# A change to a kernel

A Trainium2 kernel in Tile. Each change is traced through the code before it is run; then its result is given, and at the end why.

## The inputs

From the reference program:

~~~python
D_MODEL = 1024
BATCH = 1
SEQ = 512
DEPTH = 2
CHUNK = 64
Q_BLOCK = 128
HEAD_DIM = 64
D_MIX = D_MODEL
A_HEADS = 6
A_LEFT_CHUNKS = 8
A_REL_MAX = 128
A_NUM_REL = CHUNK + A_REL_MAX
B_HEADS = 5
IDX_HEADS = 8
IDX_DIM = 32
TOPK_MAX = 256
C_HEADS = 5
C_Q_RANK = 384
C_KV_RANK = 256
C_NOPE = 64
C_ROPE = 32
C_V = 64
D_FF = 2816
ROPE_THETA = 10000.0
EPS = 1e-6
NEG = -1e30
A_W = A_HEADS * HEAD_DIM
B_W = B_HEADS * HEAD_DIM
C_W = C_HEADS * C_V
IN_SIZES = (A_W, A_W, A_W, B_W, B_W, B_W, IDX_HEADS * IDX_DIM, IDX_DIM, IDX_HEADS,
            C_Q_RANK, C_KV_RANK, C_ROPE)
D_IN = 3 * A_W + 3 * B_W + IDX_HEADS * IDX_DIM + IDX_DIM + IDX_HEADS + C_Q_RANK + C_KV_RANK + C_ROPE
DEPTH_2 = 1
N_MEM = 256
FOX_HEADS = D_MODEL // HEAD_DIM
FOX_W = FOX_HEADS * HEAD_DIM
SB_HEADS = D_MODEL // HEAD_DIM
SB_W = SB_HEADS * HEAD_DIM
LRU_W = D_MODEL
LRU_BLOCKS = D_MODEL // HEAD_DIM
LRU_BW = LRU_W // LRU_BLOCKS
LRU_CONV = 4
LRU_C = 8.0
MEM_HEADS = 4
MEM_W = MEM_HEADS * MEM_HD
def setup_inputs(seed=0):
    out = dict(first_inputs(seed))
    for name, value in second_inputs(seed + 1).items():
        if name != "x":
            out[name + "_2"] = value
    return out
def setup_inputs(seed=0):
    import zlib
    import numpy as np
    out = dict(_drawn_inputs(seed))
    spreads = {}
    factors = {'ffn1_norm': 3.017,
     'mix_norm': 2.918,
     'a_rel_bias': 4.658,
     'c_q_norm': 8.0,
     'c_kv_norm': 8.0,
     'ffn2_norm': 3.848,
     'attn_norm_g_2': 6.161,
     'mem_norm_g_2': 8.0,
     'fox_q_norm_g_2': 8.0,
     'fox_k_norm_g_2': 8.0,
     'lru_conv_b_2': 4.781,
     'lru_b_a_2': 46.94,
     'lru_b_x_2': 40.879,
     'mem_q_norm_g_2': 8.0,
     'mem_k_norm_g_2': 8.0,
     'b_gate_2': 29.943,
     'ffn_norm_g_2': 14.202,
     'ffn_conv_b_2': 40.447}
    for name, (base, spread) in spreads.items():
        noise = np.random.default_rng([zlib.crc32(name.encode()), seed]).standard_normal(out[name].shape)
        drawn = base * np.exp(spread * noise) if base else spread * noise
        out[name] = __import__('jax').numpy.asarray(drawn.astype(out[name].dtype))
    for name, factor in factors.items():
        out[name] = (out[name] * factor).astype(out[name].dtype)
    return out
~~~

## The kernel

This version passes the check below. Parts that the changes do not touch are left out, as marked.

~~~python
import numpy as np
from contextlib import ExitStack
import concourse.bass as bass
import concourse.tile as tile
from concourse import mybir
import concourse._compat as _compat
def _warn_once_fixed(msg, *args, **kwargs):
    pass
_compat.warn_once_per_call_stack = _warn_once_fixed
_compat.log.warn_once_per_call_stack = _warn_once_fixed
FT = mybir.dt.float32
FR = mybir.dt.float32r
AF = mybir.ActivationFunctionType
OP = mybir.AluOpType
P = 128
S = 512
D = 1024
KD = 8
DFF = 2816
NF = 22
HALVES = ((0, 12), (12, 22))
DEPTH = 2
NEG = -1e30
EPS = 1e-6
A_H, B_H, C_H = 6, 5, 5
OFF = (0, 128, 384, 768)
SLOTS = {"hs": 8, "ys": 8, "qk": 4, "v": 4, "pt": 6}
PRM = {}
NPRM = 0
def _prm(name, n):
    global NPRM
    PRM[name] = NPRM
    NPRM += n
for _l in range(DEPTH):
    _prm(f"ffn1_{_l}", 8)
    _prm(f"mix_{_l}", 8)
    _prm(f"ffn2_{_l}", 8)
    _prm(f"cq_{_l}", 3)
    _prm(f"ckv_{_l}", 2)
_prm("final", 8)
for _n, _c in (("attn2", 8), ("memn", 8), ("ffnn2", 8), ("fqg", 1), ("fkg", 1), ("cw", 32), ("cb", 8), ("ba", 8),
               ("bx", 8), ("lam", 8), ("mqg", 2), ("mkg", 2), ("bg", 32), ("fcw", 66), ("fcb", 22), ("bf", 1)):
    _prm(_n, _c)
def _cols(W, cols):
    K = W.shape[0]
    return W[:, cols].reshape(K // P, P, len(cols)).transpose(1, 0, 2).reshape(P, -1)
def _tiles(W, n=P):
    K, N = W.shape
    return np.ascontiguousarray(
        W.reshape(K // P, P, N // n, n).transpose(2, 1, 0, 3).reshape(N // n, P, K // P * n))
def _down(W):
    out = []
    for a, b in HALVES:
        g = (b - a) // 2
        h = W[a * P:b * P].reshape(2, g, P, 8, P).transpose(3, 0, 2, 1, 4).reshape(16, P, g * P)
        out.append(np.ascontiguousarray(h))
    return out
def _rot_table(dim, rows):
    inv = (np.float32(10000.0) ** (-np.arange(0, dim, 2, dtype=np.float32) / np.float32(dim))).astype(np.float32)
    ang = (np.arange(S, dtype=np.float32)[None, :] * inv[:, None]).astype(np.float32)
    c, s = np.cos(ang).astype(np.float32), np.sin(ang).astype(np.float32)
    c = np.concatenate([c, c], 0)
    s = np.concatenate([-s, s], 0)
    r = rows // dim
    return np.tile(c, (r, 1)), np.tile(s, (r, 1))
def layout(i):
# ... lines 67 to 77 left out
    for n in ("fox_q_norm_g", "fox_k_norm_g"):
        pc.append(np.tile(j[n], 2)[:, None])
# ... lines 80 to 89 left out
    at = {"fq": 0, "fk": 1024, "fv": 2048, "ff": 3072, "lx": 3088, "lg": 4112, "sq": 5136, "sk": 6160, "sv": 7184,
          "mq": 8208}
# ... lines 92 to 112 left out
    for l in range(DEPTH):
# ... lines 114 to 139 left out
        o[f"wo_{l}"] = _tiles(i["w_out"][l])
        rel = np.clip(ar(P)[:, None] + 384 - ar(S)[None, :], -63, 128) + 63
        o[f"rel_{l}"] = np.ascontiguousarray(i["a_rel_bias"][l][:, rel])
    cb, sb = _rot_table(64, P)
# ... lines 144 to 148 left out
    fold[0:32] = np.tile(e, (1, 4))
    fold[32:64] = np.tile(e, (1, 4))
# ... lines 151 to 154 left out
class Build:
    def __init__(self, ctx, tc, I):
        self.tc, self.nc, self.I = tc, tc.nc, I
        nc = self.nc
        e = ctx.enter_context
        self.hlp = e(tc.tile_pool(name="hlp", bufs=1))
        self.wp = e(tc.tile_pool(name="wp", bufs=3))
        self.xp = e(tc.tile_pool(name="xp", bufs=1))
        self.fp = e(tc.tile_pool(name="fp", bufs=7))
        self.sp = e(tc.tile_pool(name="sp", bufs=2))
        self.cp = e(tc.tile_pool(name="cp", bufs=1))
        self.np_ = e(tc.tile_pool(name="np_", bufs=1))
        self.tp = e(tc.tile_pool(name="tp", bufs=12))
        self.pp = e(tc.tile_pool(name="pp", bufs=8, space=bass.MemoryType.PSUM))
        self.dp = e(tc.tile_pool(name="dp", bufs=1, space=bass.MemoryType.DRAM))
        self.prm = self.cp.tile([P, NPRM], FT, name="prm")
        nc.sync.dma_start(self.prm, I["prm"])
        self.cst = self.cp.tile([P, 2 * P], FT, name="cst")
        nc.sync.dma_start(self.cst, I["cst"])
        self.ident = self.cst[:, :P]
        self.ones = self.cp.tile([P, 1], FT, name="ones")
        nc.vector.memset(self.ones, 1.0)
        self.x = []
        self.wc = 0
        self.pend = []
    def hl(self, tag):
        return self.hlp.tile([P, 2, S], FR, name=tag, bufs=SLOTS[tag])
    def f(self):
        return self.fp.tile([P, S], FT, name="f")
    def mx(self):
        return self.xp.tile([P, S], FT, name="x", bufs=8)
    def ps(self):
        return self.pp.tile([P, S], FT, name="ps")
    def tiny(self, n=1):
        t = self.tp.tile([P, 8], FT, name="tiny")
        return t[:, :n]
    def g(self, name, k=0):
        c = PRM[name] + k
        return self.prm[:, c:c + 1]
    def load_x(self):
        for k in range(KD):
            t = self.mx()
            self.nc.sync.dma_start(t, self.I["xT"][k])
            self.x.append(t)
    def weights(self, ap, n):
        nc = self.nc
        raw = self.wp.tile([P, 1024], FT, name="raw", bufs=2)
        h = self.wp.tile([P, 1024], FR, name="wh", bufs=4)
        lo = self.wp.tile([P, 1024], FR, name="wl", bufs=4)
        nc.sync.dma_start(raw[:, :n], ap)
        nc.scalar.activation(h[:, :n], raw[:, :n], AF.Copy)
        self.wc += 1
        e = nc.vector if self.wc % 2 else nc.gpsimd
        e.tensor_sub(lo[:, :n], raw[:, :n], h[:, :n].bitcast(FT))
        return h, lo
    def split(self, dst, src, rows=slice(0, P), cols=slice(0, S), eng=None):
        nc = self.nc
        nc.scalar.activation(dst[rows, 0, cols], src, AF.Copy)
        (eng or nc.vector).tensor_sub(dst[rows, 1, cols], src, dst[rows, 0, cols].bitcast(FT))
    def mm3(self, out, wh, wl, xh, xl, start, stop):
        mm = self.nc.tensor.matmul
        mm(out, wh, xh, start=start, stop=False)
        mm(out, wh, xl, start=False, stop=False)
        mm(out, wl, xh, start=False, stop=stop)
    def proj(self, out, w, hs, off=0, m=P, stride=None, start=True, stop=True):
        wh, wl = w
        stride = stride or m
        n = len(hs)
        for k, h in enumerate(hs):
            c = slice(k * stride + off, k * stride + off + m)
            self.mm3(out, wh[:, c], wl[:, c], h[:, 0, :], h[:, 1, :], start and k == 0, stop and k == n - 1)
    def rstd(self, xs, d):
        nc = self.nc
        acc = None
        for k, x in enumerate(xs):
            q = self.f()
            nc.scalar.activation(q, x, AF.Square)
            if acc is None:
                acc = q
            else:
                nc.gpsimd.tensor_add(acc, acc, q)
        pt = self.ps()
        for t in range(4):
            nc.tensor.matmul(pt[:, t:t + 1], acc[:, t * P:(t + 1) * P], self.ones[:, 0:1], start=True, stop=True)
        m, y = self.tiny(4), self.np_.tile([P, 4], FT, name="rc", bufs=3)
        nc.vector.tensor_scalar(m, pt[:, 0:4], 1.0 / d, EPS, op0=OP.mult, op1=OP.add)
        self.rsqrt(y, m, 4)
        pb = self.ps()
        for t in range(4):
            nc.tensor.transpose(pb[:, t * P:(t + 1) * P], y[:, t:t + 1].to_broadcast([P, P]), self.ident)
        rb = self.np_.tile([P, S], FT, name="rb", bufs=2)
        nc.scalar.activation(rb, pb, AF.Copy)
        return rb, y
    def rsqrt(self, y, m, n):
        nc = self.nc
        e = self.tiny(n)
        nc.vector.memset(e, -0.5)
        nc.gpsimd.tensor_tensor(y, m, e, op=OP.pow)
        t = self.tiny(n)
        for _ in range(1):
            nc.vector.tensor_mul(t, y, y)
            nc.vector.tensor_mul(t, t, m)
            nc.vector.tensor_scalar(t, t, -0.5, 1.5, op0=OP.mult, op1=OP.add)
            nc.vector.tensor_mul(y, y, t)
    def scaled(self, x, g, tag="hs"):
        nc = self.nc
        t = self.hl(tag)
        nc.scalar.activation(t[:, 0, :], x, AF.Copy, scale=g)
        nc.vector.scalar_tensor_tensor(t[:, 1, :], x, g, t[:, 0, :].bitcast(FT), op0=OP.mult, op1=OP.subtract)
        return t
    def norm(self, name, spill=False):
        hs = [self.scaled(self.x[k], self.g(name, k)) for k in range(KD)]
        rb, rc = self.rstd(self.x, D)
        if spill:
            self.xd = self.dp.tile([KD, P, S], FT, name="xd", bufs=2)
            for k in range(KD):
                self.nc.sync.dma_start(self.xd[k], self.x[k])
        return hs, rb, rc
    def add_back(self, n, po):
        t = self.f()
        self.nc.sync.dma_start(t, self.xd[n])
        self.x[n] = self.mx()
        self.nc.vector.tensor_add(self.x[n], t, po)
    def hidden_tag(self, n):
        return "ys" if n < 8 else "qk" if n < 12 else "v" if n < 16 else "pt"
    def ffn(self, f, l):
        nc, I = self.nc, self.I
        hs, rb, _ = self.norm(f"ffn{f}_{l}")
        for half, (a, b) in enumerate(HALVES):
            hid = []
            for n in range(a, b):
# ... lines 286 to 296 left out
                nc.vector.tensor_mul(u, u, ga)
                t = self.hl(self.hidden_tag(n))
                self.split(t, u)
                hid.append(t)
            kg = (b - a) // 2
            wd = I[f"wd{f}{'ab'[half]}_{l}"]
            for n in range(KD):
                po = self.ps()
                for q in range(2):
                    w = self.weights(wd[2 * n + q], kg * P)
                    self.proj(po, w, hid[q * kg:(q + 1) * kg], start=q == 0, stop=q == 1)
                nc.vector.scalar_tensor_tensor(self.x[n], po, 0.5, self.x[n], op0=OP.mult, op1=OP.add)
    def head(self, q, k, rows, bias, v, sub, y, mask=None, tmp=None):
        nc = self.nc
        st = self.sp.tile([P, 1280], FT, name="st")
        for i in range(4):
            n = (i + 1) * P
            c = slice(OFF[i], OFF[i] + n)
            ps = self.ps()
            t = slice(i * P, (i + 1) * P)
            self.mm3(ps[:, :n], q[rows, 0, t], q[rows, 1, t], k[rows, 0, :n], k[rows, 1, :n], True,
                     mask is None)
            if mask is not None:
                nc.tensor.matmul(ps[:, t], self.idb, mask, start=False, stop=True)
            mn, sm = self.tiny(), self.tiny()
            nc.vector.tensor_tensor_reduce(st[:, c], ps[:, :n], bias(i), -1.0, 3e38, OP.add, OP.min, mn)
            nc.scalar.activation(st[:, c], st[:, c], AF.Exp, bias=mn, scale=-1.0, accum_out=sm)
            nc.vector.reciprocal(sm, sm)
            nc.gpsimd.tensor_scalar(st[:, c], st[:, c], sm, 0.0, op0=OP.mult, op1=OP.add)
        self.mix_values(st, v, sub, y, tmp)
    def stick(self, q, k, rows, v, sub, y, tmp):
        nc = self.nc
        st = self.sp.tile([P, 1280], FT, name="st")
        for i in range(4):
            n = (i + 1) * P
            ps = self.ps()
            t = slice(i * P, (i + 1) * P)
            self.mm3(ps[:, :n], q[rows, 0, t], q[rows, 1, t], k[rows, 0, :n], k[rows, 1, :n], True, False)
            nc.tensor.matmul(ps[:, t], self.idb, self.sbm, start=False, stop=True)
            r = self.f()
            o = OFF[i]
            nc.scalar.activation(r[:, :n], ps[:, :n], AF.Sigmoid, scale=-1.0)
            nc.scalar.activation(st[:, o:o + n], ps[:, :n], AF.Sigmoid)
            b = r[:, :n][:, ::-1]
            nc.vector.tensor_tensor_scan(b, b, b, 1.0, op0=OP.mult, op1=OP.min)
            nc.gpsimd.tensor_mul(st[:, o:o + n - 1], st[:, o:o + n - 1], r[:, 1:n])
        self.mix_values(st, v, sub, y, tmp)
    def mix_values(self, st, v, sub, y, tmp):
        nc = self.nc
        po = self.ps()
        for j in range(4):
            pt = self.ps()
            for i in range(j, 4):
                nc.tensor.transpose(pt[:, i * P:(i + 1) * P], st[:, OFF[i] + j * P:OFF[i] + (j + 1) * P], self.ident)
            w = self.hl("pt") if j != 3 else w1
            if j == 1:
                w1 = w
            c = slice(j * P, S)
            self.split(w, pt[:, c], cols=self.packed(j))
            self.pv(po, v, j, sub, w, c, j == 0, j == 3)
        self.fold(po, y, tmp)
    def packed(self, j):
        return slice(0, P) if j == 3 else slice(j * P, S)
    def vview(self, v):
        return v.rearrange("p a b -> p (a b)").rearrange("p (j h x d) -> p j h x d", j=4, h=2, x=2)
    def pv(self, po, v, j, sub, w, c, start, stop):
        va = v.rearrange("p a b -> p (a b)")
        o = j * 256 + sub * P
        b = self.packed(j)
        self.nc.tensor.matmul(po[:, c], va[:, o:o + P], w[:, 0, b], start=start, stop=False)
        self.nc.tensor.matmul(po[:, c], va[:, o:o + P], w[:, 1, b], start=False, stop=stop)
    def fold(self, po, y, tmp):
        t = self.f() if tmp is None else tmp
        self.nc.scalar.activation(t[0:64], po[64:128], AF.Copy)
        self.nc.vector.tensor_add(y, po[0:64], t[0:64])
    def values(self, ps, vs, t, rc, heads, off=0):
        nc = self.nc
        for p, v in enumerate(vs):
            nh = min(2, heads - 2 * p)
            src = ps[:, off + p * P:off + p * P + nh * 64].rearrange("p (h d) -> p h d", d=64)
            vv = self.vview(v)
            nc.scalar.activation(vv[:, t, :nh, 0, :], src, AF.Copy, scale=rc)
            nc.vector.scalar_tensor_tensor(vv[:, t, :nh, 1, :], src, rc, self.vview(v.bitcast(FT))[:, t, :nh, 0, :],
                                           op0=OP.mult, op1=OP.subtract)
    def tokens(self, hs, ws, wn, kg, n, done, nt=4):
        K = len(hs)
        for t in range(nt):
            out = self.ps()
            c = slice(t * P, (t + 1) * P)
            for k in range(K):
                wh, wl = ws[k // kg]
                o = (k % kg) * wn
                self.mm3(out[:, :n], hs[k][:, 0, c], hs[k][:, 1, c], wh[:, o:o + n], wl[:, o:o + n],
                         k == 0, k == K - 1)
            done(t, out)
    def rope(self, ps, rb, scale, tab, r, rows=slice(0, P), tag="qk", src=None):
        nc = self.nc
        f, g = self.f(), self.f()
        src = src or rows
        nc.vector.scalar_tensor_tensor(f[rows], ps[src], scale, rb[src], op0=OP.mult, op1=OP.mult)
        n = rows.stop
        for a in range(0, n, 2 * r):
# ... lines 399 to 405 left out
        return t
    def plain(self, ps, rb, scale):
        nc = self.nc
        f = self.f()
        nc.vector.scalar_tensor_tensor(f, ps, scale, rb, op0=OP.mult, op1=OP.mult)
        t = self.hl("qk")
        self.split(t, f, eng=nc.gpsimd)
        return t
    def table(self, k):
        t = self.mx()
        self.nc.sync.dma_start(t, self.I["tabs"][k])
        return t
    def out_tile(self, y):
        t = self.hl("ys")
        self.split(t, y, eng=self.nc.gpsimd)
        return t
    def mix(self, l):
        nc, I = self.nc, self.I
        hs, rb, rc = self.norm(f"mix_{l}", spill=True)
# ... lines 425 to 428 left out
        win = I[f"win_{l}"]
        def tile_of(n):
            w = self.weights(win[n], D)
            ps = self.ps()
            self.proj(ps, w, hs)
            return ps
        yslots = {}
        def yout(head):
            t, s = divmod(head, 2)
            if t // 2 not in yslots:
                yslots[t // 2] = self.hlp.tile([P, 2, S], FT, name="ys", bufs=SLOTS["ys"])
            return yslots[t // 2][64 * s:64 * s + 64, t % 2, :]
        qi = [self.rope(tile_of(n), rb, 1.0, (ci, si), 16, tag="pt") for n in range(2)]
        ps = tile_of(2)
        f = self.f()
        nc.vector.tensor_mul(f, ps, rb)
# ... lines 445 to 447 left out
        nc.tensor.matmul(pr[:96], self.cst[64:128, P:P + 96], f[64:128], start=True, stop=True)
        ki, kr = self.hl("pt"), self.mx()
        self.split(ki, pk)
        nc.scalar.activation(kr[64:96], pr[64:96], AF.Copy)
        wh, wl = self.weights(I[f"wiw_{l}"], 64)
        pw = self.ps()
        for t in range(4):
            c = slice(t * P, (t + 1) * P)
            for k in range(KD):
                self.mm3(pw[:, 8 * t:8 * t + 8], hs[k][:, 0, c], hs[k][:, 1, c], wh[:, 8 * k:8 * k + 8],
                         wl[:, 8 * k:8 * k + 8], k == 0, k == KD - 1)
        iw = self.np_.tile([P, 4, 16], FT, name="iw")[:, :, :8]
        for t in range(4):
            nc.vector.tensor_scalar(iw[:, t, :], pw[:, 8 * t:8 * t + 8], rc[:, t:t + 1], 0.0625, op0=OP.mult, op1=OP.mult)
        sel = [None] + [self.mx() for _ in range(3)]
        for i in range(1, 4):
            n = (i + 1) * P
            t = slice(i * P, (i + 1) * P)
            sc = sel[i][:, :n]
            for h in range(8):
                r = slice(32 * (h % 4), 32 * (h % 4) + 32)
                q = qi[h // 4]
                ps = self.ps()
                self.mm3(ps[:, :n], q[r, 0, t], q[r, 1, t], ki[r, 0, :n], ki[r, 1, :n], True, True)
                e = self.f()
                nc.scalar.activation(e[:, :n], ps[:, :n], AF.Relu)
                if h:
                    nc.vector.scalar_tensor_tensor(sc, e[:, :n], iw[:, i, h:h + 1], sc, op0=OP.mult, op1=OP.add)
                else:
                    nc.vector.tensor_scalar(sc, e[:, :n], iw[:, i, h:h + 1], None, op0=OP.mult)
            nc.vector.memset(sc[0:64, n - 64:n], NEG)
        lat = []
        for n in range(5):
            ps = tile_of(3 + n)
            f = self.f()
            nc.vector.tensor_mul(f, ps, rb)
            lat.append(f)
        cq = [self.scaled(lat[n], self.g(f"cq_{l}", n), "ys") for n in range(3)]
        ckv = [self.scaled(lat[3 + n], self.g(f"ckv_{l}", n), "ys") for n in range(2)]
        rq, _ = self.rstd(lat[:3], 384)
        rk, rkc = self.rstd(lat[3:], 256)
        mq = self.mx()
        nc.vector.tensor_scalar(mq[0:64], rq[0:64], 96.0 ** -0.5, None, op0=OP.mult)
        nc.vector.scalar_tensor_tensor(mq[64:128], rq[64:128], 96.0 ** -0.5, tk[64:128], op0=OP.mult, op1=OP.mult)
        wkn = self.weights(I[f"wukv_{l}"][0], 640)
        wv = self.weights(I[f"wukv_{l}"][1], 640)
        cv = [self.hl("v") for _ in range(3)]
        self.tokens(ckv, [wv], 320, 2, 320, lambda t, p: self.values(p, cv, t, rkc[:, t:t + 1], C_H))
        for p in range(3):
            m = P if p < 2 else 64
            pkn = self.ps()
            self.proj(pkn[:m], wkn, ckv, off=p * P, m=m, stride=320)
            for s in range(2 if p < 2 else 1):
                h = 2 * p + s
                k = self.hl("qk")
                f = self.f()
                a = slice(64 * s, 64 * s + 64)
                nc.vector.tensor_mul(f[0:64], pkn[a], rk[a])
                nc.sync.dma_start(f[64:96], kr[64:96])
                self.split(k, f[0:96], rows=slice(0, 96), eng=nc.gpsimd)
                w = self.weights(I[f"wuq_{l}"][h], 384)
                pq = self.ps()
                self.proj(pq, w, cq)
                f, g = self.f(), self.f()
                nc.vector.tensor_mul(f, pq, mq)
                nc.scalar.activation(g[64:96], f[96:128], AF.Copy)
                nc.vector.tensor_add(f[64:96], f[64:96], g[64:96])
                q = self.hl("qk")
                self.split(q, f[0:96], rows=slice(0, 96), eng=nc.gpsimd)
                self.head(q, k, slice(0, 96), lambda i: dmask[:, S - (i + 1) * P:], cv[p], s, yout(11 + h))
        wa = [self.weights(I[f"wav_{l}"][g], 768) for g in range(4)]
        av = [self.hl("ys") for _ in range(3)]
        self.tokens(hs, wa, 384, 2, 384, lambda t, p: self.values(p, av, t, rc[:, t:t + 1], A_H))
        for p in range(3):
            q = self.plain(tile_of(8 + 2 * p), rb, 0.125)
            k = self.plain(tile_of(9 + 2 * p), rb, 1.0)
            for s in range(2):
                bt = self.f()
                nc.sync.dma_start(bt, I[f"rel_{l}"][2 * p + s])
                nc.gpsimd.memset(bt[0:64, 448:512], NEG)
                self.head(q, k, slice(64 * s, 64 * s + 64), lambda i: bt[:, S - (i + 1) * P:], av[p], s, yout(2 * p + s))
        cb, sb = self.table(0), self.table(1)
        wb = [self.weights(I[f"wbv_{l}"][g], 640) for g in range(4)]
        bv = [self.hl("v") for _ in range(3)]
        self.tokens(hs, wb, 320, 2, 320, lambda t, p: self.values(p, bv, t, rc[:, t:t + 1], B_H))
        for i in range(1, 4):
            sc = sel[i][:, :(i + 1) * P]
            for _ in range(16):
                m8 = self.tiny(8)
                nc.vector.max(m8, sc)
                nc.vector.match_replace(sc, m8, sc, -3e38)
            nc.vector.tensor_scalar(sc, sc, -2e38, NEG, op0=OP.is_gt, op1=OP.mult)
        for p in range(3):
            r = slice(0, P if p < 2 else 64)
            psq = tile_of(14 + 2 * p)
            q = self.rope(psq, rb, 0.125, (cb, sb), 32, r)
            if p < 2:
                k = self.rope(tile_of(15 + 2 * p), rb, 1.0, (cb, sb), 32, r)
            else:
                k = self.rope(psq, rb, 1.0, (cb, sb), 32, r, src=slice(64, 128))
            for s in range(2 if p < 2 else 1):
                self.head(q, k, slice(64 * s, 64 * s + 64),
                          lambda i: sel[i][:, :(i + 1) * P] if i else dmask[:, 384:],
                          bv[p], s, yout(6 + 2 * p + s))
        ys = [self.hl("hs") for _ in range(KD)]
        order = (0, 1, 2, 6, 7, 3, 4, 5)
        for k in order:
            self.split(ys[k], yslots[k // 2][:, k % 2, :])
        po = {}
        w = {}
        def part(n, ks):
            if n not in po:
                w[n] = self.weights(I[f"wo_{l}"][n], D)
                po[n] = self.ps()
            for k in ks:
                c = slice(k * P, (k + 1) * P)
                self.mm3(po[n], w[n][0][:, c], w[n][1][:, c], ys[k][:, 0, :], ys[k][:, 1, :], k == 0, k == 5)
        for n in range(3):
            part(n, order[:-1])
# ... lines 567 to 572 left out
    def final(self):
        nc = self.nc
        rb, _ = self.rstd(self.x, D)
        for k in range(KD):
            nc.vector.scalar_tensor_tensor(self.x[k], self.x[k], self.g("final", k), rb, op0=OP.mult, op1=OP.mult)
    def consts2(self):
        nc = self.nc
        BF = mybir.dt.bfloat16
        c = self.cp
        self.bones = c.tile([P, 2], FT, name="bones")
# ... lines 583 to 585 left out
        self.idb = c.tile([P, P], BF, name="idb")
# ... lines 587 to 591 left out
        self.sbm = c.tile([P, P], BF, name="sbm")
# ... lines 593 to 596 left out
        self.fxm = c.tile([P, P], BF, name="fxm")
        nc.vector.tensor_copy(self.fxm, t[:, P:2 * P])
        self.lru_c = c.tile([P, 8], FT, name="lru_c")
        lam = self.prm[:, PRM["lam"]:PRM["lam"] + 8]
        e = self.tiny(8)
        nc.scalar.activation(e, lam, AF.Abs)
        nc.scalar.activation(e, e, AF.Exp, scale=-1.0)
        nc.scalar.activation(e, e, AF.Ln, bias=self.ones[:, 0:1])
        m = self.tiny(8)
        nc.vector.tensor_scalar(m, lam, -1.0, 0.0, op0=OP.mult, op1=OP.max)
        nc.vector.tensor_add(m, m, e)
        nc.vector.tensor_scalar(self.lru_c, m, -8.0, None, op0=OP.mult)
        self.gq8 = c.tile([P, 3], FT, name="gq8")
        nc.vector.tensor_scalar(self.gq8[:, 0:1], self.g("fqg"), 0.125, None, op0=OP.mult)
        nc.vector.tensor_scalar(self.gq8[:, 1:3], self.prm[:, PRM["mqg"]:PRM["mqg"] + 2], -0.0625, None, op0=OP.mult)
        self.mixed = [self.mx() for k in range(KD)]
    def col_rms(self, fs, sel, d, n):
        nc = self.nc
        nt = fs[0].shape[-1] // P
        pt = self.ps()
        acc = None
        for f in fs:
            q = self.f()[:, :nt * P]
            nc.scalar.activation(q, f, AF.Square)
            if acc is None:
                acc = q
            else:
                nc.gpsimd.tensor_add(acc, acc, q)
        for t in range(nt):
            nc.tensor.matmul(pt[:, n * t:n * t + n], acc[:, t * P:(t + 1) * P], sel, start=True, stop=True)
        m, y = self.tiny(nt * n), self.np_.tile([P, 8], FT, name="cr", bufs=4)[:, :nt * n]
        nc.vector.tensor_scalar(m, pt[:, :nt * n], 1.0 / d, EPS, op0=OP.mult, op1=OP.add)
        self.rsqrt(y, m, nt * n)
        return y
    def col_bcast(self, y, n, nt=4):
        nc = self.nc
        pb = self.ps()
        if n > 1:
            w = self.f()
            nc.vector.tensor_copy(w.rearrange("p (a d) -> p a d", d=P // n)[:, :nt * n],
                                  y.unsqueeze(2).to_broadcast([P, nt * n, P // n]))
        for t in range(nt):
            src = w[:, t * P:(t + 1) * P] if n > 1 else y[:, t:t + 1].to_broadcast([P, P])
            nc.tensor.transpose(pb[:, t * P:(t + 1) * P], src, self.ident)
        return pb
    def qknorm(self, ps, rb, gain):
        nc = self.nc
        f = self.f()
        nc.vector.tensor_mul(f, ps, rb)
        y = self.col_rms([f], self.bones, 64, 2)
        pb = self.col_bcast(y, 2)
        nc.vector.scalar_tensor_tensor(f, pb, gain, f, op0=OP.mult, op1=OP.mult)
        t = self.hl("qk")
        self.split(t, f, eng=nc.gpsimd)
        return t
    def vgroup(self, hs, name, grp, rc):
        w = [self.weights(self.I[name][2 * grp + q], 1024) for q in range(2)]
        vs = [self.hl("v") for _ in range(2)]
        self.tokens(hs, w, 256, 4, 256, lambda t, p: self.values(p, vs, t, rc[:, t:t + 1], 4))
        return vs
    def branch(self, n, ys, hs, rb):
        nc, I = self.nc, self.I
        for d in range(KD):
# ... lines 660 to 675 left out
    def conv(self, out, x, taps, b):
        nc = self.nc
        n = len(taps)
        nc.vector.tensor_scalar(out, x, taps[n - 1], b, op0=OP.mult, op1=OP.add)
        for d in range(1, n):
            nc.vector.scalar_tensor_tensor(out[:, d:], x[:, :S - d], taps[n - 1 - d], out[:, d:],
                                           op0=OP.mult, op1=OP.add)
    def ring(self, name, i):
        return self.rings[name][i % len(self.rings[name])]
    def fox(self, hs, rb, rc):
        nc, I = self.nc, self.I
# ... lines 687 to 703 left out
        dc = self.dp.tile([16, S], FT, name="dc")
        nc.sync.dma_start(dc, cum)
        fq = self.np_.tile([P, 4, 16], FT, name="iw")
        nc.scalar.activation(fq.rearrange("p a b -> p (a b)"), pq[:, :64], AF.Copy)
        ys = []
# ... lines 709 to 722 left out
                def bias(i):
                    t = self.ring("bt", i)
                    n = (i + 1) * P
                    nc.gpsimd.tensor_scalar(t[:, :n], fb[:, :n], -1.0, fq[:, i, h:h + 1], op0=OP.mult, op1=OP.add)
                    return t[:, :n]
# ... lines 728 to 731 left out
    def lru(self, hs, rb, rc):
        nc, I = self.nc, self.I
        wa = self.weights(I["w2la_"], D)
        wx = self.weights(I["w2lx_"], D)
        ys = []
        for d in range(KD):
# ... lines 738 to 771 left out
            nc.gpsimd.tensor_mul(v, v, u)
            nc.scalar.activation(v, v, AF.Tanh, scale=float(np.sqrt(2 / np.pi)))
            nc.vector.scalar_tensor_tensor(u, v, 1.0, u, op0=OP.add, op1=OP.mult)
            nc.vector.scalar_tensor_tensor(u, u, 0.5, xc, op0=OP.mult, op1=OP.mult)
            ys.append(self.out_tile(u))
        self.branch(1, ys, hs, rb)
    def sb(self, hs, rb, rc):
        nc, I = self.nc, self.I
        ys = []
        for p in range(8):
            if p % 2 == 0:
                vs = self.vgroup(hs, "w2sv", p // 2, rc)
            qk = []
            for nm, scale in (("w2sq", 0.125), ("w2sk", 1.0)):
                w = self.weights(I[nm][p], D)
                ps = self.ps()
                self.proj(ps, w, hs)
                qk.append(self.plain(ps, rb, scale))
            y = self.ring("y", p)
            for s in range(2):
                self.stick(qk[0], qk[1], slice(64 * s, 64 * s + 64), vs[p % 2], s, y[64 * s:64 * s + 64],
                           self.ring("fold", s))
            ys.append(self.out_tile(y))
        self.branch(2, ys, hs, rb)
    def memkv(self):
        nc, I = self.nc, self.I
        M = 256
        xs = []
        for k in range(0, KD, 2):
            t = self.f()
            nc.sync.dma_start(t.rearrange("p (a b) -> p a b", a=2), I["memT"][k:k + 2].rearrange("a p b -> p a b"))
            xs += [t[:, :M], t[:, M:]]
        hs = []
        for k in range(KD):
            if k % 2 == 0:
                t = self.hl("qk")
            o = slice((k % 2) * M, (k % 2) * M + M)
            g = self.g("memn", k)
            nc.scalar.activation(t[:, 0, o], xs[k], AF.Copy, scale=g)
            nc.vector.scalar_tensor_tensor(t[:, 1, o], xs[k], g, t[:, 0, o].bitcast(FT), op0=OP.mult, op1=OP.subtract)
            hs.append(t[:, :, o])
        y = self.col_rms(xs, self.ones[:, 0:1], D, 1)
        pb = self.col_bcast(y, 1, 2)
        rb = self.f()
        nc.scalar.activation(rb[:, :M], pb[:, :M], AF.Copy)
        mk = []
        for h in range(4):
            fs = []
            for d in range(2):
                w = self.weights(I["w2mk"][2 * h + d], D)
                ps = self.ps()
                self.proj(ps[:, :M], w, hs)
                f = self.f()[:, :M]
                nc.vector.tensor_mul(f, ps[:, :M], rb[:, :M])
                fs.append(f)
            yk = self.col_rms(fs, self.ones[:, 0:1], 256, 1)
            pb = self.col_bcast(yk, 1, 2)
            t = self.hl("v")
            for d in range(2):
                nc.vector.scalar_tensor_tensor(fs[d], pb[:, :M], self.g("mkg", d), fs[d], op0=OP.mult, op1=OP.mult)
                self.split(t, fs[d], cols=slice(d * M, d * M + M))
            mk.append(t)
        mv = []
        for c in range(2):
            ws = [self.weights(I["w2mv"][4 * c + g], 1024) for g in range(4)]
            ps = [self.ps() for _ in range(2)]
            for k in range(KD):
                wh, wl = ws[k // 2]
                o = slice((k % 2) * 512, (k % 2) * 512 + 512)
                for t in range(2):
                    a = slice(t * P, (t + 1) * P)
                    self.mm3(ps[t], hs[k][:, 0, a], hs[k][:, 1, a], wh[:, o], wl[:, o], k == 0, k == KD - 1)
            row = []
            for t in range(2):
                v = self.hl("pt")
                nc.scalar.activation(v[:, 0, :], ps[t], AF.Copy, scale=y[:, t:t + 1])
                nc.vector.scalar_tensor_tensor(v[:, 1, :], ps[t], y[:, t:t + 1], v[:, 0, :].bitcast(FT),
                                               op0=OP.mult, op1=OP.subtract)
                row.append(v)
            mv.append(row)
        self.mk, self.mv = mk, mv
    def mem(self, hs, rb, rc):
        nc, I = self.nc, self.I
        M = 256
        ys = []
        for h in range(4):
            fs = []
            for d in range(2):
                w = self.weights(I["w2mq"][2 * h + d], D)
# ... lines 861 to 863 left out
                nc.vector.tensor_mul(f, ps, rb)
                fs.append(f)
            yq = self.col_rms(fs, self.ones[:, 0:1], 256, 1)
            pb = self.col_bcast(yq, 1)
            qs = []
            for d in range(2):
                nc.vector.scalar_tensor_tensor(fs[d], pb, self.gq8[:, 1 + d:2 + d], fs[d], op0=OP.mult, op1=OP.mult)
                t = self.hl("qk")
                self.split(t, fs[d], eng=nc.gpsimd)
                qs.append(t)
            st = self.sp.tile([P, 1280], FT, name="st")
            for i in range(4):
                ps = self.ps()
                t = slice(i * P, (i + 1) * P)
                for d in range(2):
                    o = slice(d * M, d * M + M)
                    k = self.mk[h]
                    self.mm3(ps[:, :M], qs[d][:, 0, t], qs[d][:, 1, t], k[:, 0, o], k[:, 1, o], d == 0, d == 1)
                mn, sm = self.tiny(), self.tiny()
                nc.vector.tensor_reduce(mn, ps[:, :M], axis=mybir.AxisListType.X, op=OP.min)
                c = slice(i * M, i * M + M)
                nc.scalar.activation(st[:, c], ps[:, :M], AF.Exp, bias=mn, scale=-1.0, accum_out=sm)
                nc.vector.reciprocal(sm, sm)
                nc.gpsimd.tensor_scalar(st[:, c], st[:, c], sm, 0.0, op0=OP.mult, op1=OP.add)
            W = []
            for t in range(2):
                pt = self.ps()
                for i in range(4):
                    nc.tensor.transpose(pt[:, i * P:(i + 1) * P], st[:, i * M + t * P:i * M + (t + 1) * P], self.ident)
                w = self.hl("pt")
                self.split(w, pt)
                W.append(w)
            for d in range(2):
                po = self.ps()
                o = (h % 2) * M + d * P
                for t in range(2):
                    v = self.mv[h // 2][t]
                    self.mm3(po, v[:, 0, o:o + P], v[:, 1, o:o + P], W[t][:, 0, :], W[t][:, 1, :], t == 0, t == 1)
                y = self.hl("ys")
                self.split(y, po)
                ys.append(y)
        self.branch(3, ys, hs, rb)
    def block2(self, which="mem,fox,lru,sb", norm=False):
        nc = self.nc
# ... lines 908 to 910 left out
        self.md = self.dp.tile([KD, P, S], FT, name="md")
        if norm:
            self.final()
        hs, rb, rc = self.norm("attn2", spill=True)
        if "mem" in which:
            self.memkv()
        self.rings = {n: [self.mx() for _ in range(2)] for n in ("bt", "fb", "y", "fold")}
        for n in which:
            getattr(self, n)(hs, rb, rc)
        ms = []
        for k in range(KD):
            m = self.f()
            nc.sync.dma_start(m, self.md[k])
            t = self.hl("ys")
            self.split(t, m)
            ms.append(t)
# ... lines 927 to 932 left out
        nc, I = self.nc, self.I
        hs, rb, _ = self.norm("ffnn2")
# ... lines 935 to 961 left out
FULL = (("ffn", 1, 0), ("mix", 0), ("ffn", 2, 0), ("ffn", 1, 1), ("mix", 1), ("ffn", 2, 1), ("block2", "mem,fox,lru,sb", True),
        ("ffn2",))
def body(ctx, tc, I, O, stages=FULL):
    b = Build(ctx, tc, I)
    b.load_x()
    for st in stages:
        getattr(b, st[0])(*st[1:])
    for k in range(KD):
        tc.nc.sync.dma_start(O["out"][k], b.x[k])
def kernel(**inputs):
# ... lines 972 to 974 left out
    arrays, I = {}, {}
    for name, a in layout(inputs).items():
        arrays[f"in_{name}_dram"] = a
        I[name] = nc.dram_tensor(f"in_{name}_dram", a.shape, FT, kind="ExternalInput").ap()
    O = {"out": nc.dram_tensor("out_0_dram", (KD, P, S), FT, kind="ExternalOutput").ap()}
# ... lines 980 to 985 left out
~~~

## The check

Each version is built for the chip and then run in the instruction-level simulator with its race detector on. The run must end, and the outputs must be finite and agree with the reference within bounds. A version can fail by a data race, a semaphore race, a deadlock, NaN or inf, wrong values, a read of memory that it has not written, or a refusal by the build. The simulator fills memory that was never written with NaN and refuses most reads of bytes that still belong to an earlier tile. Tile gives a tile its slot at its first write; tiles of one tag take their slots in the order in which the code first writes them, while other ready work may be reordered; a deadlock over slots is found when the kernel is built.

## Change 1, to the kernel above

~~~diff
--- before.py
+++ after.py
@@ -24,6 +24,9 @@
 EPS = 1e-6
 A_H, B_H, C_H = 6, 5, 5
 OFF = (0, 128, 384, 768)
+BANKS = {"pd": 3, "pa": 4, "po": 1}
+TBUFS = {"tiny": 4, "ta": 6, "t8": 2}
+FBUFS = {"f": 5, "fa": 2}
 SLOTS = {"hs": 8, "ys": 8, "qk": 4, "v": 4, "pt": 6}
 PRM = {}
 NPRM = 0
@@ -164,8 +167,8 @@
         self.sp = e(tc.tile_pool(name="sp", bufs=2))
         self.cp = e(tc.tile_pool(name="cp", bufs=1))
         self.np_ = e(tc.tile_pool(name="np_", bufs=1))
-        self.tp = e(tc.tile_pool(name="tp", bufs=12))
-        self.pp = e(tc.tile_pool(name="pp", bufs=8, space=bass.MemoryType.PSUM))
+        self.tp = e(tc.tile_pool(name="tp", bufs=6))
+        self.pp = e(tc.tile_pool(name="pp", bufs=1, space=bass.MemoryType.PSUM))
         self.dp = e(tc.tile_pool(name="dp", bufs=1, space=bass.MemoryType.DRAM))
         self.prm = self.cp.tile([P, NPRM], FT, name="prm")
         nc.sync.dma_start(self.prm, I["prm"])
@@ -179,14 +182,14 @@
         self.pend = []
     def hl(self, tag):
         return self.hlp.tile([P, 2, S], FR, name=tag, bufs=SLOTS[tag])
-    def f(self):
-        return self.fp.tile([P, S], FT, name="f")
+    def f(self, tag="f"):
+        return self.fp.tile([P, S], FT, name=tag, bufs=FBUFS[tag])
     def mx(self):
         return self.xp.tile([P, S], FT, name="x", bufs=8)
-    def ps(self):
-        return self.pp.tile([P, S], FT, name="ps")
-    def tiny(self, n=1):
-        t = self.tp.tile([P, 8], FT, name="tiny")
+    def ps(self, tag="pd"):
+        return self.pp.tile([P, S], FT, name=tag, bufs=BANKS[tag])
+    def tiny(self, n=1, tag="tiny"):
+        t = self.tp.tile([P, 8], FT, name=tag, bufs=TBUFS[tag])
         return t[:, :n]
     def g(self, name, k=0):
         c = PRM[name] + k
@@ -226,13 +229,19 @@
     def rstd(self, xs, d):
         nc = self.nc
         acc = None
-        for k, x in enumerate(xs):
-            q = self.f()
-            nc.scalar.activation(q, x, AF.Square)
-            if acc is None:
-                acc = q
-            else:
-                nc.gpsimd.tensor_add(acc, acc, q)
+        for x in xs:
+            acc = self.square(acc, x)
+        return self.rstd_of(acc, d)
+    def square(self, acc, x):
+        nc = self.nc
+        q = self.f()
+        nc.scalar.activation(q, x, AF.Square)
+        if acc is None:
+            return q
+        nc.gpsimd.tensor_add(acc, acc, q)
+        return acc
+    def rstd_of(self, acc, d):
+        nc = self.nc
         pt = self.ps()
         for t in range(4):
             nc.tensor.matmul(pt[:, t:t + 1], acc[:, t * P:(t + 1) * P], self.ones[:, 0:1], start=True, stop=True)
@@ -312,13 +321,13 @@
         for i in range(4):
             n = (i + 1) * P
             c = slice(OFF[i], OFF[i] + n)
-            ps = self.ps()
+            ps = self.ps("pa")
             t = slice(i * P, (i + 1) * P)
             self.mm3(ps[:, :n], q[rows, 0, t], q[rows, 1, t], k[rows, 0, :n], k[rows, 1, :n], True,
                      mask is None)
             if mask is not None:
                 nc.tensor.matmul(ps[:, t], self.idb, mask, start=False, stop=True)
-            mn, sm = self.tiny(), self.tiny()
+            mn, sm = self.tiny(1, "ta"), self.tiny(1, "ta")
             nc.vector.tensor_tensor_reduce(st[:, c], ps[:, :n], bias(i), -1.0, 3e38, OP.add, OP.min, mn)
             nc.scalar.activation(st[:, c], st[:, c], AF.Exp, bias=mn, scale=-1.0, accum_out=sm)
             nc.vector.reciprocal(sm, sm)
@@ -329,7 +338,7 @@
         st = self.sp.tile([P, 1280], FT, name="st")
         for i in range(4):
             n = (i + 1) * P
-            ps = self.ps()
+            ps = self.ps("pa")
             t = slice(i * P, (i + 1) * P)
             self.mm3(ps[:, :n], q[rows, 0, t], q[rows, 1, t], k[rows, 0, :n], k[rows, 1, :n], True, False)
             nc.tensor.matmul(ps[:, t], self.idb, self.sbm, start=False, stop=True)
@@ -343,9 +352,9 @@
         self.mix_values(st, v, sub, y, tmp)
     def mix_values(self, st, v, sub, y, tmp):
         nc = self.nc
-        po = self.ps()
+        po = self.ps("po")
         for j in range(4):
-            pt = self.ps()
+            pt = self.ps("pa")
             for i in range(j, 4):
                 nc.tensor.transpose(pt[:, i * P:(i + 1) * P], st[:, OFF[i] + j * P:OFF[i] + (j + 1) * P], self.ident)
             w = self.hl("pt") if j != 3 else w1
@@ -366,7 +375,7 @@
         self.nc.tensor.matmul(po[:, c], va[:, o:o + P], w[:, 0, b], start=start, stop=False)
         self.nc.tensor.matmul(po[:, c], va[:, o:o + P], w[:, 1, b], start=False, stop=stop)
     def fold(self, po, y, tmp):
-        t = self.f() if tmp is None else tmp
+        t = self.f("fa") if tmp is None else tmp
         self.nc.scalar.activation(t[0:64], po[64:128], AF.Copy)
         self.nc.vector.tensor_add(y, po[0:64], t[0:64])
     def values(self, ps, vs, t, rc, heads, off=0):
@@ -467,25 +476,30 @@
             for h in range(8):
                 r = slice(32 * (h % 4), 32 * (h % 4) + 32)
                 q = qi[h // 4]
-                ps = self.ps()
+                ps = self.ps("pa")
                 self.mm3(ps[:, :n], q[r, 0, t], q[r, 1, t], ki[r, 0, :n], ki[r, 1, :n], True, True)
-                e = self.f()
+                e = self.f("fa")
                 nc.scalar.activation(e[:, :n], ps[:, :n], AF.Relu)
                 if h:
                     nc.vector.scalar_tensor_tensor(sc, e[:, :n], iw[:, i, h:h + 1], sc, op0=OP.mult, op1=OP.add)
                 else:
                     nc.vector.tensor_scalar(sc, e[:, :n], iw[:, i, h:h + 1], None, op0=OP.mult)
             nc.vector.memset(sc[0:64, n - 64:n], NEG)
-        lat = []
-        for n in range(5):
-            ps = tile_of(3 + n)
+        cq, ckv = [], []
+        acc = None
+        for n in range(3):
             f = self.f()
-            nc.vector.tensor_mul(f, ps, rb)
-            lat.append(f)
-        cq = [self.scaled(lat[n], self.g(f"cq_{l}", n), "ys") for n in range(3)]
-        ckv = [self.scaled(lat[3 + n], self.g(f"ckv_{l}", n), "ys") for n in range(2)]
-        rq, _ = self.rstd(lat[:3], 384)
-        rk, rkc = self.rstd(lat[3:], 256)
+            nc.vector.tensor_mul(f, tile_of(3 + n), rb)
+            cq.append(self.scaled(f, self.g(f"cq_{l}", n), "ys"))
+            acc = self.square(acc, f)
+        rq, _ = self.rstd_of(acc, 384)
+        acc = None
+        for n in range(2):
+            f = self.f()
+            nc.vector.tensor_mul(f, tile_of(6 + n), rb)
+            ckv.append(self.scaled(f, self.g(f"ckv_{l}", n), "ys"))
+            acc = self.square(acc, f)
+        rk, rkc = self.rstd_of(acc, 256)
         mq = self.mx()
         nc.vector.tensor_scalar(mq[0:64], rq[0:64], 96.0 ** -0.5, None, op0=OP.mult)
         nc.vector.scalar_tensor_tensor(mq[64:128], rq[64:128], 96.0 ** -0.5, tk[64:128], op0=OP.mult, op1=OP.mult)
@@ -522,7 +536,7 @@
             q = self.plain(tile_of(8 + 2 * p), rb, 0.125)
             k = self.plain(tile_of(9 + 2 * p), rb, 1.0)
             for s in range(2):
-                bt = self.f()
+                bt = self.f("fa")
                 nc.sync.dma_start(bt, I[f"rel_{l}"][2 * p + s])
                 nc.gpsimd.memset(bt[0:64, 448:512], NEG)
                 self.head(q, k, slice(64 * s, 64 * s + 64), lambda i: bt[:, S - (i + 1) * P:], av[p], s, yout(2 * p + s))
@@ -533,7 +547,7 @@
         for i in range(1, 4):
             sc = sel[i][:, :(i + 1) * P]
             for _ in range(16):
-                m8 = self.tiny(8)
+                m8 = self.tiny(8, "t8")
                 nc.vector.max(m8, sc)
                 nc.vector.match_replace(sc, m8, sc, -3e38)
             nc.vector.tensor_scalar(sc, sc, -2e38, NEG, op0=OP.is_gt, op1=OP.mult)
@@ -873,13 +887,13 @@
                 qs.append(t)
             st = self.sp.tile([P, 1280], FT, name="st")
             for i in range(4):
-                ps = self.ps()
+                ps = self.ps("pa")
                 t = slice(i * P, (i + 1) * P)
                 for d in range(2):
                     o = slice(d * M, d * M + M)
                     k = self.mk[h]
                     self.mm3(ps[:, :M], qs[d][:, 0, t], qs[d][:, 1, t], k[:, 0, o], k[:, 1, o], d == 0, d == 1)
-                mn, sm = self.tiny(), self.tiny()
+                mn, sm = self.tiny(1, "ta"), self.tiny(1, "ta")
                 nc.vector.tensor_reduce(mn, ps[:, :M], axis=mybir.AxisListType.X, op=OP.min)
                 c = slice(i * M, i * M + M)
                 nc.scalar.activation(st[:, c], ps[:, :M], AF.Exp, bias=mn, scale=-1.0, accum_out=sm)
@@ -887,14 +901,14 @@
                 nc.gpsimd.tensor_scalar(st[:, c], st[:, c], sm, 0.0, op0=OP.mult, op1=OP.add)
             W = []
             for t in range(2):
-                pt = self.ps()
+                pt = self.ps("pa")
                 for i in range(4):
                     nc.tensor.transpose(pt[:, i * P:(i + 1) * P], st[:, i * M + t * P:i * M + (t + 1) * P], self.ident)
                 w = self.hl("pt")
                 self.split(w, pt)
                 W.append(w)
             for d in range(2):
-                po = self.ps()
+                po = self.ps("po")
                 o = (h % 2) * M + d * P
                 for t in range(2):
                     v = self.mv[h // 2][t]
~~~

### Trace

1. The diff, in order.
 - Constants: `BANKS` {pd 3, pa 4, po 1}, `TBUFS` {tiny 4, ta 6, t8 2}, `FBUFS` {f 5, fa 2}.
 - Pools: `tp` and `pp` defaults become 6 and 1, while `fp` keeps bufs=7 as its default.
 - `f`, `ps`, `tiny` take a tag and pass its count as `bufs`.
 - `rstd` is cut into `square` and `rstd_of`.
 - `head`: scores in "pa", statistics in "ta". `stick`: scores in "pa".
 - `mix_values`: `po` in "po", `pt` in "pa". `fold`: temporary in "fa".
 - `mix`: index scores in "pa", `e` in "fa"; latents are streamed instead of collected in `lat`; `bt` in "fa"; `m8` in "t8".
 - `mem`: scores and transposes in "pa", statistics in "ta", output in "po".

2. Space. PSUM held 8 slots of [128, 512] fp32, one 2 KiB bank each. Now 3 + 4 + 1 = 8 banks. The `f` tiles were 7 and are 5 + 2 = 7. The small tiles were 12 and are 4 + 6 + 2 = 12. The totals are unchanged, so nothing new has to fit.

3. `square` and `rstd_of`. The first call has `acc` None and returns `q`; later calls add in place with `nc.gpsimd.tensor_add(acc, acc, q)`, all SBUF operands, legal for GpSimd. With eight x tiles from the "x" tag, `rstd` needs `acc` plus one or two `q`. Five "f" slots suffice there, since each `q` frees after its add. The arithmetic is the same as before.

4. The streamed latents. Trip n=0: `f` is written by `tensor_mul` from `tile_of(3)` and `rb`; `scaled` writes a "ys" tile; `square` returns `acc`. Trip n=1: a new `f`, then a new `q` added into `acc`. Trip n=2 is the same. The old tile indices were 3 to 7; now `3 + n` for n in 0..2 gives 3, 4, 5 and `6 + n` for n in 0..1 gives 6, 7. The gains stay `cq_` 0..2 and `ckv_` 0..1, and the order on "ys" stays three then two. Live "f" at most: `acc`, `f`, `q`, with room for prefetch. Does `rk` lack an "rb" slot, with `rb`, `rq` and `rk` on two slots? `rq` is last read by the two `mq` instructions, which depend on `rq`, `tk` and a slot of "x", not on `rk`; `rk` can take its slot after them.

5. "pa" and "po" in `head` and `mix_values`. Four scores take the four "pa" banks; each is freed by its reduce. `po` is first written by the j=0 `pv`, after the j=0 `pt` has been split. The j=1..3 `pt` take freed "pa" banks; `fold` frees "po". The next head's `po` waits for that fold, which depends on nothing from the next head. No circle appears here.

6. "ta": `mn`, `sm` per block, six slots is three blocks' worth. `mn` frees after Exp and `sm` after the GpSimd scaling. "t8": each `m8` is written by `max` and freed by `match_replace`, so two slots rotate.

7. "fa". In the A part, `bt` is held over one head, and `fold` takes the second slot. The order is bt0, t0, bt1, t1. bt1 waits for the reduces of head 0; t1 waits for the `tensor_add` of fold 0. Both are earlier work. In the index scores, `e` is freed by the accumulation that follows it.

8. "pd" with three banks. `for n in range(3): part(n, order[:-1])` keeps three `po[n]` open, exactly three. Whether the remaining parts release each before n=3 opens lies in lines left out after it. `memkv` holds two `ps` for its values, and `col_rms` then `col_bcast` hold one each; these fit.

9. "f" outside `mix`, where code is untouched but the count fell from 7 to 5. `qknorm`: `f`, `q`, `w`, three. The visible part of `mem`: `fs` two, plus `acc` and `q`, four. `lru`, `fox`, `branch` and `ffn` allocate in lines left out, so no count is made there.

10. `memkv`, run by hand. `for k in range(0, KD, 2)` makes `t = self.f()` four times: T0..T3, each written by a `dma_start` and cut into `xs += [t[:, :M], t[:, M:]]`. All have tag "f" and occupy four of five slots. The `hs` loop reads every half, but the tiles are not finished with, because `y = self.col_rms(xs, self.ones[:, 0:1], D, 1)` reads all eight halves again.

11. Inside `col_rms`, trip one: `q = self.f()[:, :nt * P]` with nt = 256 // 128 = 2; `activation(q, f, AF.Square)` of T0's first half takes the fifth slot, and `acc = q`. Trip two: a second `q` is first written by the Square of T0's second half. It needs a sixth "f" slot. Which of the five can be released first?
 - T0 still has as an accessor that same Square, `xs[1]`.
 - T1, T2 and T3 still have the Squares of `xs[2]` to `xs[7]`. Each of these writes a `q` that comes later in the "f" order than the one waiting.
 - `acc` is read by the adds of every later `q` and by the `pt` matmuls after them.
 
 So every holder waits on the second `q` or on one after it.

12. Can reordering or a second tag break that circle? "fa" has two slots of its own, but `col_rms` calls `self.f()` with the default tag "f" and `bufs=FBUFS[tag]` = 5. The pool's bufs=7 default is overridden by that argument, as `hl` does with `SLOTS[tag]`. Reordering other work cannot help: first writes of one tag keep code order, and the four T loads precede the squares. Before the change, 4 + 1 + 1 = 6 of 7 slots sufficed, with one left for the next `q`; that is why the same lines passed.

13. Is `memkv` reached? `FULL` holds `("block2", "mem,fox,lru,sb", True)`, and `block2` prints `if "mem" in which: self.memkv()`. The lines left out before it cannot be read, but the call is printed after the norm and nothing printed turns it off.

14. Weighing. The renamed tags in `head`, `stick`, `mix` and `mem` close, and the streamed latents compute the same values. The shortage in `memkv` holds on every schedule: four loaded tiles plus `acc` fill tag "f", and the second `q` can never get a slot. It is met when slots are assigned, before any data could be wrong. The forecast is a deadlock over slots found at build time.

Verdict before the run: it deadlocks (chance of passing: 3 in 100).

### Result

The version deadlocked.

~~~text
DeadlockException: Deadlock detected!
Tile wh_17174 (needed by I-17177, InstActivation from kernel.py::208) is waiting for a slot of tag 'wh' (without tag= or offset=, a tile's tag is its name) of pool 'wp' (bufs=4); all of that tag's slots are held by wh_16984, wh_17017, wh_17079, wh_17112.
Tile raw_17268 (needed by I-17271, InstDMACopy from kernel.py::207) is waiting for a slot of tag 'raw' (without tag= or offset=, a tile's tag is its name) of pool 'wp' (bufs=2); all of that tag's slots are held by raw_17173, raw_17206.
Tile f_16944 (needed by I-16945, InstActivation from kernel.py::634) is waiting for a slot of tag 'f' (without tag= or offset=, a tile's tag is its name) of pool 'fp' (bufs=5); all of that tag's slots are held by f_16913, f_16915, f_16917, f_16919, f_16942.
If the tiles on a line above must be live at the same time, raise bufs= for their tag or give some of them another tag.
  line 994, in kernel: with tile.TileContext(nc) as tc:
~~~

## Trying a fix

Steps 10 to 12 found this: f_16913, f_16915, f_16917 and f_16919 are the four loads, f_16942 is `acc`, and f_16944 is the second `q`, short at bufs=5. The wh_17174 and raw_17268 waits follow from it. Two loads need slots outside "f"; "fa" has two idle.

~~~diff
--- before.py
+++ after.py
@@ -813,5 +813,5 @@
         xs = []
         for k in range(0, KD, 2):
-            t = self.f()
+            t = self.f("fa" if k < 4 else "f")
             nc.sync.dma_start(t.rearrange("p (a b) -> p a b", a=2), I["memT"][k:k + 2].rearrange("a p b -> p a b"))
             xs += [t[:, :M], t[:, M:]]
~~~

Two loads take the two "fa" slots left by the last fold of `mix`; the other two, `acc` and one `q` make four of five "f" slots. Later in `memkv`, `rb`, two `fs`, `acc` and `q` make exactly five, and each `q` frees at its add. No space is added. The remaining risk is a second shortage in `lru`, `fox`, `branch` or `ffn2`, whose left-out lines ran with seven "f" slots and eight shared banks before. Chance of passing: 66 in 100.

The patched version passed the check.

The pass confirms the shortage in `memkv`, and shows that the left-out lines in which the forecast placed its remaining risk build with the smaller counts; the patched version was not run on a chip. "Two loads need slots outside" is false: one would do, since three loads, `acc` and one `q` make five. For the check the patch cures the fault. It gives up a little of the split, as "fa" now also holds loads.

## Why change 1 failed

Tiles of one tag are first written in code order, as the check's text states, so a later `q` cannot pass the one that waits. That a tile keeps its slot until its last accessor is not stated there, but the holders in the message fit it. Before the change, `bufs=7` protected these lines with one slot to spare.

On a chip. The build stops while the instructions are being ordered, so no program exists and nothing reaches a chip.

The trace in hindsight. The forecast before the first run was right. Steps 10 to 12 decided it and hold: they count the slots, and step 12 explains the original pass. Step 9 leaves out the key loop of `memkv`, where `rb`, two `fs`, `acc` and `q` come to exactly five; the patched version keeps that loop and passes, which settles it. Steps 8 and 9 leave open what rests on left-out lines: the remaining `part` calls, and `lru`, `fox`, `branch` and `ffn`. The patch leaves those alone, so its pass closes those doubts as well.

To carry over. When a change splits a pool into tags with fewer slots each, count for every caller of a shrunken tag, touched or not, the tiles that must be live at once: those kept in a list or a variable for a later read that cannot run before the next temporary is written, plus any accumulator and the next temporary. The tag needs at least that many slots.
